# A change to a kernel

A Trainium2 kernel in raw Bass. Each change is traced through the code before it is run; then its result is given, and at the end why.

## The inputs

From the reference program:

~~~python
D_MODEL = 1024
BATCH = 1
SEQ = 512
DEPTH = 2
CHUNK = 64
N_MIXERS = 2
EPS = 1e-6
MLA_HEADS = 8
QK_NOPE = 128
QK_ROPE = 64
V_HEAD = 128
Q_LORA = 384
KV_LORA = 256
ROPE_THETA = 10000.0
Q_BLOCK = 128
SSM_WIDTH = D_MODEL
SSM_GROUP = 16
SSM_GROUPS = SSM_WIDTH // SSM_GROUP
SSM_STATE = 64
DT_MIN = 1e-3
DT_MAX = 1e-1
D_FF = 2816
CONV_W = 3
N_MLA_LAYERS = (DEPTH + 1) // 2
N_SSM_LAYERS = DEPTH // 2
kernel_name = "hybrid_mla_s5_convffn_stream_encoder"
~~~

The reference program's inputs, by name, type and shape:

~~~text
x: float32 [1, 512, 1024]
positions: int32 [1, 512]
mla_w_a: float32 [1, 1024, 704]
mla_g_q: float32 [1, 384]
mla_g_kv: float32 [1, 256]
mla_w_uq: float32 [1, 384, 1536]
mla_w_ukv: float32 [1, 256, 2048]
mla_w_o: float32 [1, 1024, 1024]
ssm_w_in: float32 [1, 1024, 1024]
ssm_lambda_re: float32 [1, 64, 64]
ssm_lambda_im: float32 [1, 64, 64]
ssm_log_dt: float32 [1, 64]
ssm_b_re: float32 [1, 64, 64, 16]
ssm_b_im: float32 [1, 64, 64, 16]
ssm_c_re: float32 [1, 64, 16, 64]
ssm_c_im: float32 [1, 64, 16, 64]
ssm_d: float32 [1, 1024]
ssm_w_glu: float32 [1, 1024, 2048]
ffn_w_up: float32 [2, 1024, 5632]
ffn_conv_w: float32 [2, 3, 5632]
ffn_conv_b: float32 [2, 5632]
ffn_w_down: float32 [2, 2816, 1024]
g_mix: float32 [2, 1024]
g_ffn: float32 [2, 1024]
g_final: float32 [1024]
~~~

## The kernel

This version passes the check below. Parts that the changes do not touch are left out, as marked.

~~~python
from contextlib import ExitStack
import numpy as np
import concourse.bass as bass
from concourse import mybir
P = 128
D, S, DEPTH = 1024, 512, 2
KD = D // P
TT = S // P
EPS = 1e-6
CHUNK = 64
HEADS, NOPE, ROPE, VH = 8, 128, 64, 128
Q_LORA, KV_LORA = 384, 256
KQ, KKV = Q_LORA // P, KV_LORA // P
# ... lines 14 to 18 left out
G, PS, C = 64, 64, 16
NQ = G // 2
# ... lines 21 to 25 left out
RW = 2
RH = 3
# ... lines 28 to 38 left out
FR = mybir.dt.float32r
# ... lines 40 to 46 left out
BLOCKS = {n: b for n, b, _ in PHASES}
UNITS = {n: u for n, _, u in PHASES}
# ... lines 49 to 137 left out
def build(nc, d):
    ctx = ExitStack()
    with ctx:
# ... lines 141 to 149 left out
        def sem(name):
            return ctx.enter_context(nc.semaphore(name))
        X = keep("X", [P, KD, S])
# ... lines 153 to 159 left out
        RAW = [keep(f"RAW{i}", [P, 8 * P]) for i in range(RW)]
        WH = [keep(f"WH{i}", [P, 8 * P], FR) for i in range(RH)]
# ... lines 162 to 170 left out
        GAIN = keep("GAIN", [P, 5 * KD + KQ + KKV])
# ... lines 172 to 201 left out
        FIRST_CHUNKS, _ = place("FIRST_CHUNKS", [P, S], F32, attn_end - 2048)
        PT = [None, None]
        PT[1], _ = place("PT1", [P, TT, S], F32, stat_at)
        CT = [None, None]
        for i in range(2):
            CT[i], _ = place(f"CT{i}", [P, S], F32, q_at + 2048 * (6 + i))
        FB, _ = place("FB", [P, S], F32, q_at + 2048 * 5)
        SSKV, _ = place("SSKV", [P, S], F32, q_at + 2048 * 4)
        RAWR = [place(f"RAWR{i}", [P, S], F32, ah_at + 2048 * (5 + i))[0] for i in range(3)]
        TMP, COS, SIN = (place(n, [P, S], F32, al_at + 2048 * (5 + i))[0] for i, n in enumerate(("TMP", "COS", "SIN")))
        SWAPPED = (TMP, SQ[0])
        POSI, at = place("POSI", [P, P], I32, ql_at)
        NSIN, at = place("NSIN", [P, P], F32, at)
        POSF, at = place("POSF", [P, P], F32, at)
        KANG, at = place("KANG", [P, P], F32, at)
        TRIG = [None, None]
        TRIG[0], at = place("COSQ", [P, P], F32, at)
        TRIG[1], at = place("SINQ", [P, P], F32, at)
        WARM, _ = place("WARM", [P, S], F32, at)
        ET, at = place("ET", [P, NJ, 2, QJ, P], F32, A0)
        WC, at = place("WC", [P, NQ, NK], F32, at)
        WS, at = place("WS", [P, NQ, NK], F32, at)
        f0 = at
        Z, CV = [None, None], [None, None]
        for i in range(2):
            Z[i], at = place(f"Z{i}", [P, S + 2], F32, at)
            CV[i], at = place(f"CV{i}", [P, S], F32, at)
        SG, at = place("SG", [P, S], F32, at)
        HH, at = place("HH", [P, S], F32, at)
        OO = [None, None]
        for i in (1, 0):
            OO[i], at = place(f"OO{i}", [P, 2, QJ, C, LQ], F32, at)
        TA, at = place("TA", [P, QJ, C, LQ], F32, at)
        TB, at = place("TB", [P, QJ, C, LQ], F32, at)
        at = max(at, attn_end)
        PWR, at = place("PWR", [P, NQ, LQ + 1], F32, at)
        PWI, at = place("PWI", [P, NQ, LQ + 1], F32, at)
        CRE, at = place("CRE", [P, NQ, C], F32, at)
        CIN, at = place("CIN", [P, NQ, C], F32, at)
        bbr_at = at
        BBR, at = place("BBR", [P, NQ, C], F32, at)
        BBI, at = place("BBI", [P, NQ, C], F32, at)
        BBK, at = place("BBK", [P, 2, QJ, 2 * C], F32, at)
        gm_at = at
        PT[0], _ = place("PT0", [P, TT, S], F32, gm_at)
        for i in range(TT - 1):
            PR_[i], _ = place(f"P{i}", [P, (i + 1) * P], F32, gm_at + 2048 * (i + 1))
        GM, at = place("GM", [P, 2, QJ, C, LQ], F32, at)
        BRE, _ = place("BRE", [P, NQ, C], F32, gm_at)
        BIM, _ = place("BIM", [P, NQ, C], F32, gm_at + 2048)
        KP, at = place("KP", [P, C, 2 * LQ - 1], F32, at)
        KT, at = place("KT", [P, LQ, C * LQ], F32, at)
        QX = [place(f"QX{i}", [P, S], FR, a)[0] for i, a in enumerate((bbr_at, bbr_at + 2048, at, diag_at))]
        U2, XR, XI, UB, Y2, YB, RT = ([None, None] for _ in range(7))
        U2 = [None] * 3
        TM, O2 = [None] * NJ, [None] * NJ
        at = f0
        for i in range(2):
            TM[i], at = place(f"TM{i}", [P, 2 * QJ, C * LQ], F32, at)
            O2[i], at = place(f"O2{i}", [P, 2, QJ, C * LQ], F32, at)
        for j, i in ((3, 0), (5, 1), (7, 0)):
            TM[j], O2[j] = TM[i], O2[i]
        for j in (2, 4, 6):
            TM[j], _ = place(f"TM{j}", [P, 2 * QJ, C * LQ], F32, ah_at + 2048 * j)
            O2[j], _ = place(f"O2{j}", [P, 2, QJ, C * LQ], F32, al_at + 2048 * j)
        for i in range(3):
            U2[i], at = place(f"U2{i}", [P, 2 * QJ, NK], F32, at)
        for i in range(2):
            XR[i], at = place(f"XR{i}", [P, QJ, NK + 1], F32, at)
            XI[i], at = place(f"XI{i}", [P, QJ, NK + 1], F32, at)
            UB[i], at = place(f"UB{i}", [P, LQ, NK], F32, at)
            Y2[i], at = place(f"Y2{i}", [P, 2 * QJ, NK], F32, at)
            YB[i], at = place(f"YB{i}", [P, LQ, NK], F32, at)
            RT[i], at = place(f"RT{i}", [P, QJ, NK], F32, at)
        SA, at = place("SA", [P, 2, QJ * NK], F32, at)
        SB, at = place("SB", [P, 2, QJ * NK], F32, at)
        SE, at = place("SE", [P, 2, QJ * NK], F32, at)
        VAL, _ = place("VAL", [P, S], F32, A0)
        SIG, _ = place("SIG", [P, S], F32, A0 + 2048)
        bank = [ctx.enter_context(nc.psum_tensor(f"bank{i}", [P, S], F32)) for i in range(8)]
        OD = nc.dram_tensor("od_scratch", (NJ, P, 2, QJ * C * LQ), F32, kind="Internal").ap()
        KD_ = nc.dram_tensor("kd_scratch", (NJ, P, LQ, C * LQ), F32, kind="Internal").ap()
        UD = nc.dram_tensor("ud_scratch", (NJ, P, LQ, NK), F32, kind="Internal").ap()
        TD = nc.dram_tensor("td_scratch", (3, P, P), F32, kind="Internal").ap()
        YD = nc.dram_tensor("yd_scratch", (NJ, P, LQ, NK), F32, kind="Internal").ap()
        s_raw = [sem(f"raw{i}_loaded") for i in range(RW)]
        s_hi, s_lo, s_mm, s_ev = sem("w_hi"), sem("w_lo"), sem("block_done"), sem("bank_read")
        s_rawh, s_hih, s_loh = [sem("raw0_half"), sem("raw1_half")], sem("w_hi_half"), sem("w_lo_half")
        s_thi, s_act = sem("tile_hi"), sem("tile_lo")
        s_sq, s_ss = sem("squared"), sem("sq_summed")
        s_st, s_std, s_dg, s_bc, s_rstd = sem("stat"), sem("std"), sem("diag"), sem("bcast"), sem("rstd")
        s_x = [sem(f"x{k}_loaded") for k in range(KD)]
        s_par, s_tab, s_pos, s_const = sem("gain_loaded"), sem("tables_loaded"), sem("pos_loaded"), sem("const_made")
        s_sml, s_ang, s_trig = sem("lambda_loaded"), sem("angles"), sem("trig")
        s_ra, s_cs, s_tdw, s_tdr = sem("rotary_angles"), sem("rotary_trig"), sem("trig_written"), sem("trig_spread")
        s_tv, s_fb, s_un, s_uh = sem("latent_squares"), sem("factor_copied"), sem("unit_done"), sem("unit_hi")
        s_read = {"kq": sem("kq_read"), "v": sem("v_read"), "r": sem("rope_read")}
        s_rq, s_rh, s_qr = sem("rope_turned"), sem("rope_hi"), sem("rope_halves")
        s_fc, s_mk, s_qx = sem("first_chunks_loaded"), sem("mask_rows"), [sem(f"QX{i}_copied") for i in range(4)]
        s_den, s_b, s_bb, s_neg = sem("ssm_den"), sem("B_loaded"), sem("B_made"), sem("C_negated")
        s_swp = [sem("even_halves_swapped"), sem("odd_halves_swapped")]
        s_sc, s_mx, s_p, s_pn, s_pt, s_ptc, s_pv = (sem(n) for n in (
            "scores", "row_max", "exps", "probs", "probs_t", "probs_t_copied", "pv"))
        s_c, s_cv, s_sg, s_h = (sem(n) for n in ("tap2", "conv", "gate", "hidden"))
        s_spar, s_pw, s_wk, s_wcs = sem("s5_loaded"), sem("powers"), sem("turn_powers"), sem("turns")
        s_O, s_G, s_bbk, s_et, s_etc = sem("O"), sem("G"), sem("BBK"), sem("ET"), sem("ET_copied")
        s_kp, s_k0, s_kt, s_kw, s_ow = sem("KP"), sem("K0"), sem("KT"), sem("kd_written"), sem("od_written")
        s_tmr, s_or = [sem(f"TM{j}_loaded") for j in range(NJ)], [sem(f"O{j}_loaded") for j in range(NJ)]
        s_uw, s_ur = sem("ud_written"), [sem(f"U{i}_loaded") for i in range(3)]
        s_rt, s_E, s_X, s_Y, s_g = sem("RT"), sem("E"), sem("states"), sem("Y"), sem("gelu")
        s_yw, s_yr = [sem("even_yd_written"), sem("odd_yd_written")], [sem("YB0_loaded"), sem("YB1_loaded")]
        s_sig = sem("sigmoid")
        s_fin, s_out = sem("final"), sem("out_written")
        s_lh, s_xh, s_sqh, s_ssh, s_mh, s_sdh, s_rch, s_bch, s_xg = (sem(n) for n in (
            "last_block_half", "last_x_half", "last_square_half", "sums_half", "stat_half", "final_std_half", "factor_half",
            "factor_spread_half", "x_weighted"))
        HALF = (slice(0, S // 2), slice(S // 2, S))
        SPARE = {FIRST["glu"] + 3: KD - 2, FIRST["glu"] + 4: KD - 4}
        def w_hi(b):
            if b in SPARE:
                return GH[:, SPARE[b]:SPARE[b] + 2, :].rearrange("p a s -> p (a s)")
            return WH[b % RH][:]
        def w_lo(b):
            if b in SPARE:
                return GL[:, SPARE[b]:SPARE[b] + 2, :].rearrange("p a s -> p (a s)")
            return WL[b % RH][:]
        COLUMN_TILES = (slice(0, 64), slice(64, 128))
        PARTS = ((0, 3), (3, 5), (5, 7), (7, 8))
        LAST3 = range(KD - 3, KD)
        LAST = {(j, h): (BANK[NBLOCKS - KD + j] if h == 0 else 6 if j == KD - 3 else BANK[NBLOCKS - KD + j - 1])
                for j in LAST3 for h in range(2)}
        HALF_W = (slice(0, 4 * P), slice(4 * P, 8 * P))
        block = ctx.enter_context(nc.Block())
        def gain(kind, k):
            g0 = {"mix0": 0, "mix1": KD, "ffn0": 2 * KD, "ffn1": 3 * KD, "final": 4 * KD,
                  "q": 5 * KD, "kv": 5 * KD + KQ}[kind]
            return GAIN[:, g0 + k:g0 + k + 1]
        def span(name):
            return range(FIRST[name], FIRST[name] + BLOCKS[name])
        def cmaj(dram):
            return bass.AP(dram.tensor, dram.offset, [[NK, P], [C * LQ * NK, GJ], [1, NK]])
        @block.sync
        def _(sp):
            def load(b):
                if b >= NBLOCKS:
                    return
                name = PHASE_OF[b]
                if b >= RW:
                    sp.wait_ge(s_lo, b - RW + 1)
                n = UNITS[name] * P
                sp.dma_start(RAW[b % RW][:, :n], d["w_" + name][b - FIRST[name]]).then_inc(s_raw[b % RW], 16)
            def load_half(b, h):
                sp.dma_start(RAW[b][:, HALF_W[h]], d["w_wa"][b][:, HALF_W[h]]).then_inc((s_rawh if h == 0 else s_raw)[b], 16)
# ... lines 355 to 363 stand in the diff
            load_half(0, 1)
            load_half(1, 1)
            for k in range(4, KD):
                x_in(k)
            load(2)
            for n in ("lr", "li", "ld"):
                sp.dma_start(small[n][:], d[n]).then_inc(s_sml, 16)
            load(3)
            for t, n in ((IDENT, "ident"), (CONV, "conv"), (DCOL, "dcol")):
                sp.dma_start(t[:], d[n]).then_inc(s_tab, 16)
            for c in range(TT):
                sp.dma_start(POSI[32 * c:32 * c + 32, :], d["pos"][P * c:P * c + P].partition_broadcast(32)).then_inc(s_pos, 16)
            sp.dma_start(INV[:], d["inv"]).then_inc(s_pos, 16)
            for t, n in ((CRE, "cre"), (CIN, "cim"), (MASK, "mask")):
                sp.dma_start(t[:], d[n]).then_inc(s_spar, 16)
            sp.dma_start(FIRST_CHUNKS[:], d["first_chunks"]).then_inc(s_fc, 16)
            def spill(j):
                sp.wait_ge(s_O, j + 1)
                sp.dma_start(OD[j], OO[j % 2][:].rearrange("p r q c s -> p r (q c s)")).then_inc(s_ow, 16)
            def lags(j):
                sp.wait_ge(s_kt, j + 1)
                sp.dma_start(KD_[j], KT[:]).then_inc(s_kw, 16)
            def tables():
                for n, t in enumerate((TRIG[0], TRIG[1], NSIN)):
                    sp.wait_ge(s_cs, n + 1)
                    sp.dma_start(TD[n], t[:]).then_inc(s_tdw, 16)
                sp.wait_ge(s_tdw, 16 * 3)
                for t in (COS, SIN):
                    for a in range(0, P, 32):
                        n = 0 if t is COS else 2 if a % 64 == 0 else 1
                        sp.dma_start(t[a:a + 32, :].rearrange("f (c p) -> f c p", c=TT),
                                     TD[n].rearrange("(c f) p -> f c p", c=TT)).then_inc(s_tdr, 16)
            def swap(k):
                if k == 0:
                    sp.wait_ge(s_ev, WA_READ[5])
                else:
                    sp.wait_ge(s_read["r"], k)
                if k == 1:
                    sp.wait_ge(s_ss, KD + 5)
                if k >= 2:
                    sp.wait_ge(s_rq, k - 1)
                for r0 in range(0, P, 32):
                    r1 = r0 + 32 if r0 % 64 == 0 else r0 - 32
                    sp.dma_start(SWAPPED[k % 2][r0:r0 + 32, :], RAWR[k % 3][r1:r1 + 32, :]).then_inc(s_swp[k % 2], 16)
            def rope_copy(h):
                rows = slice(64 * (h % 2), 64 * (h % 2) + 64)
                sp.wait_ge(s_mk, 2)
                sp.wait_ge(s_rh, h // 2 + 2)
                if h >= 4:
                    sp.wait_ge(s_sc, 4 * (h - 4) + 4)
                sp.dma_start(QX[h % 4][rows, :].bitcast(F32), QRS[rows, h, :].bitcast(F32)).then_inc(s_qx[h % 4], 16)
            ROPE_COPY_AT = {FIRST["wo"]: (1,), FIRST["wo"] + 1: (2, 3, 4, 5), FIRST["wo"] + 2: (6, 7)}
            for b in range(4, FIRST["win"] + 4):
                load(b)
                if b == FIRST["uq"]:
                    tables()
                if b in SWAP_AT:
                    swap(SWAP_AT[b])
                for h in ROPE_COPY_AT.get(b, ()):
                    rope_copy(h)
                if b == FIRST["wo"] + 5:
                    sp.wait_ge(s_pv, HEADS)
                    for t, n in ((BRE, "bre"), (BIM, "bim")):
                        sp.dma_start(t[:], d[n]).then_inc(s_b, 16)
                if b in SPILL_AT:
                    what, j = SPILL_AT[b]
                    if what == "O":
                        spill(j)
                    else:
                        lags(j)
            def u_out(j):
                sp.wait_ge(s_ev, nth(FIRST["win"] + j))
                sp.dma_start(UD[j], UB[j % 2][:]).then_inc(s_uw, 16)
            def u_in(j):
                if j >= 3:
                    sp.wait_ge(s_Y, j - 2)
                sp.wait_ge(s_uw, 16 * (j + 1))
                sp.dma_start(U2[j % 3][:], cmaj(UD[j])).then_inc(s_ur[j % 3], 16)
            def y_in(j):
                if j >= 2:
                    sp.wait_ge(s_act, TILE0["y"] + j - 1)
                sp.wait_ge(s_yw[j % 2], 16 * (j // 2 + 1))
                sp.dma_start(YB[j % 2][:], YD[j]).then_inc(s_yr[j % 2], 16)
            def lags_in(j):
                k = KD_[j]
                sp.wait_ge(s_kw, 16 * (j + 1))
                if j in PLACE_FREE:
                    sp.wait_ge(s_Y, PLACE_FREE[j])
                sp.dma_start(TM[j][:], bass.AP(k.tensor, k.offset, [[C * LQ, P], [C * LQ * P, GJ], [1, C * LQ]])
                             ).then_inc(s_tmr[j], 16)
            sp.wait_ge(s_act, TILE0["h02"] + THIRDS[2][1])
            for j in (0, 1, 6):
                lags_in(j)
            load(FIRST["win"] + 4)
            sp.wait_ge(s_mm, nth(FIRST["win"] - 1))
            lags_in(2)
            for t in range(NJ):
                u_out(t)
                u_in(t)
                if t >= 3:
                    y_in(t - 3)
                load(FIRST["win"] + 5 + t)
                if t in LAGS_AT:
                    lags_in(LAGS_AT[t])
            for j in range(NJ - 3, NJ):
                y_in(j)
            for b in range(FIRST["win"] + 5 + NJ, NBLOCKS):
                load(b)
            for h in range(2):
                for i, (k, e) in enumerate(PARTS[:-1] if h == 1 else PARTS):
                    sp.wait_ge(s_fin, len(PARTS) * h + i + 1)
                    sp.dma_start(d["out"][k:e, :, HALF[h]].rearrange("k p s -> p k s"), X[:, k:e, HALF[h]]
                                 ).then_inc(s_out, 16)
            sp.wait_ge(s_out, 16 * 2 * len(PARTS))
        @block.scalar
        def _(act):
            act_ = nc.scalar.activation
            def hi(b):
                if b >= NBLOCKS:
                    return
                n = UNITS[PHASE_OF[b]] * P
                act.wait_ge(s_raw[b % RW], 16 * (b // RW + 1))
                if b in SPARE:
                    act.wait_ge(s_mm, nth(FIRST["win"] + NJ - 1))
                elif b >= RH and PHASE_OF[b - RH] in ("ukv", "uq"):
                    act.wait_ge(s_un, UNIT_END[b - RH])
                elif b >= RH:
                    act.wait_ge(s_mm, nth(b - RH))
                act_(w_hi(b)[:, :n], RAW[b % RW][:, :n], ACT.Copy).then_inc(s_hi, 1)
            def std(norm):
                act.wait_ge(s_st, NORMS.index(norm) + 1)
                if norm in ("kv", "q"):
                    act.wait_ge(s_tv, NORMS.index(norm))
                act_(STD[:], MSQ[:] if norm in ("kv", "q") else bank[2][:, 0:TT], ACT.Sqrt, bias=EPST[:, 0:1],
                     scale=1.0 / WIDTH.get(norm, D)).then_inc(s_std, 1)
            def square(src, dst, key, j):
                act_(dst[:], src, ACT.Square).then_inc(s_sq, 1)
            sm = small
            def x_hi(k):
                act.wait_ge(s_x[k], 16)
                act_(GH[:, k, :], X[:, k, :], ACT.Identity, scale=gain("mix0", k)).then_inc(s_thi, 1)
            def x_square(k):
                if k >= 2:
                    act.wait_ge(s_ss, k - 1)
                square(X[:, k, :], SQ[k % 2], "x", k)
            def latent_square(b, j, used):
                act.wait_ge(s_mm, nth(b))
                act.wait_ge(s_ss, used)
                square(bank[BANK[b]][:], SQ[j], "c", b)
            def latent_hi(b, j):
                act.wait_ge(s_ev, WA_READ[b])
                act_(AH[:, b, :], CT[j][:], ACT.Copy).then_inc(s_thi, 1)
            def factor(norm, dst):
                act.wait_ge(s_bc, NORMS.index(norm) + 1)
                act_(dst[:], bank[3][:], ACT.Copy).then_inc(s_fb, 1)
# ... lines 519 to 525 stand in the diff
                if k == 1:
                    hi_half(1, 0)
                if k == 3:
                    hi_half(0, 1)
                    hi_half(1, 1)
            for k in range(2):
                x_square(k)
            hi(2)
            for k in range(2, 6):
                x_square(k)
            hi(3)
            for k in range(6, KD):
                x_square(k)
            act.wait_ge(s_sml, 16 * 3)
            act_(sm["dt"][:], sm["ld"][:], ACT.Exp).then_inc(s_trig, 1)
            latent_square(0, 0, KD)
            latent_square(1, 1, KD)
            act.wait_ge(s_ang, 1)
            act_(sm["mag"][:], sm["ldt"][:], ACT.Exp).then_inc(s_trig, 1)
            act.wait_ge(s_const, 1)
            std("x")
            hi(4)
            hi(5)
            latent_square(2, 0, KD + KKV)
            factor("x", RSTD)
            std("kv")
            hi(6)
            latent_square(3, 1, KD + KKV)
            factor("kv", FB)
            latent_hi(0, 0)
            latent_hi(1, 1)
            hi(7)
            latent_square(4, 0, KD + KKV + 1)
            std("q")
            hi(8)
            for n in range(2):
                act.wait_ge(s_ra, n + 1)
                act_(TRIG[n][:], TRIG[n][:], ACT.Sin).then_inc(s_cs, 1)
            act.wait_ge(s_cs, 2)
            act_(NSIN[:], TRIG[1][:], ACT.Copy, scale=-1.0).then_inc(s_cs, 1)
            for n, t in enumerate((sm["cs"], sm["sn"])):
                act.wait_ge(s_ang, n + 2)
                act_(t[:], t[:], ACT.Sin).then_inc(s_trig, 1)
            def unit_hi(u):
                kind, i = unit_kind(u)
                act.wait_ge(s_un, u + 1)
                src = bank[UNIT_BANK[u]][:]
                if kind == "k":
                    act_(KH[:, i, :], src, ACT.Copy).then_inc(s_uh, 1)
                elif kind == "n":
                    act_(QH[:, i, :], src, ACT.Copy).then_inc(s_uh, 1)
                elif kind == "v":
                    b, t = i // TT, i % TT
                    act_(V[:, t, 512 * b:512 * b + 512], src, ACT.Copy).then_inc(s_read["v"], 1)
                else:
                    if i >= 2:
                        act.wait_ge(s_qr, i - 1)
                    act_(RAWR[(i + 1) % 3][:], src, ACT.Copy).then_inc(s_read["r"], 1)
            def key_rope_hi():
                act.wait_ge(s_rq, 1)
                act_(KR1[:], RAWR[0][:], ACT.Copy).then_inc(s_rh, 1)
            def rope_hi(r, parts=(0, 1)):
                act.wait_ge(s_rq, r + 2)
                t = RAWR[(r + 1) % 3]
                if 0 in parts:
                    act_(QRS[0:64, 2 * r, :], t[0:64, :], ACT.Copy)
                if 1 in parts:
                    act_(QRS[64:128, 2 * r + 1, :], t[64:128, :], ACT.Copy).then_inc(s_rh, 1)
            unit_hi(0)
            unit_hi(1)
            factor("q", FB)
            unit_hi(2)
            latent_hi(2, 0)
            unit_hi(3)
            unit_hi(4)
            latent_hi(3, 1)
            unit_hi(5)
# ... lines 603 to 646 left out
            def hi_part(b, h):
                act.wait_ge(s_raw[b % RW], 16 * (b // RW + 1))
                act.wait_ge(s_un, UNIT_END[b - RH])
                m = act_(WH[b % RH][:, HALF_W[h]], RAW[b % RW][:, HALF_W[h]], ACT.Copy)
                if h == 1:
                    m.then_inc(s_hi, 1)
# ... lines 653 to 677 left out
            def next_tile(key, kind, j, b):
                act.wait_ge(s_ev, nth(b))
                if kind != "final":
                    act_(GH[:, j, :], X[:, j, :], ACT.Identity, scale=gain(kind, j)).then_inc(s_thi, 1)
                square(X[:, j, :], SQ[j % 2], key, j)
                if kind == "final":
                    act_(X[:, j, :], X[:, j, :], ACT.Identity, scale=gain(kind, j)).then_inc(s_xg, 1)
# ... lines 685 to 765 left out
            def final_squares(h):
                for i, j in enumerate(LAST3):
# ... lines 768 to 772 left out
                    act_(SQ[j % 2][:, HALF[h]], X[:, j, HALF[h]], ACT.Square).then_inc(s_sqh, 1)
                    if j < KD - 1:
                        act_(X[:, j, HALF[h]], X[:, j, HALF[h]], ACT.Identity, scale=gain("final", j)).then_inc(s_xg, 1)
# ... lines 776 to 819 left out
            y_tile(NJ - 1)
            for i in range(KD):
                b = FIRST["glu"] + 2 * i + 1
                for p in range(2):
                    act.wait_ge(s_mm, nth(b - 1 + p))
                    if b - 1 + p + RH not in SPARE:
                        hi(b - 1 + p + RH)
                if i > 0:
                    act.wait_ge(s_ev, nth(b - 2))
                act_(SIG[:], bank[BANK[b]][:], ACT.Sigmoid).then_inc(s_sig, 1)
                next_tile("n_glu", "ffn1", i, b)
            ffn(1, ("n_glu", "n_dn12", "final"))
            act_(STD[:], STD[:], ACT.Sqrt)
            for h in range(2):
                final_squares(h)
                final_std(h)
            k, e = PARTS[-1]
            act.wait_ge(s_fin, 2 * len(PARTS))
            nc.scalar.dma_start(d["out"][k:e, :, HALF[1]].rearrange("k p s -> p k s"), X[:, k:e, HALF[1]]).then_inc(s_out, 16)
        @block.vector
        def _(dve):
            v = nc.vector
            def lo(b):
                if b >= NBLOCKS:
                    return
                n = UNITS[PHASE_OF[b]] * P
                dve.wait_ge(s_hi, b + 1)
                v.tensor_tensor(w_lo(b)[:, :n], RAW[b % RW][:, :n], w_hi(b)[:, :n].bitcast(F32),
                                ALU.subtract).then_inc(s_lo, 1)
            def add_square(key, j, ss=None, first=False):
                ss = ss or SS
                n = SQ0[key] + j
                dve.wait_ge(s_sq, n + 1)
                if first:
                    v.tensor_copy(ss[:], SQ[j % 2][:]).then_inc(s_ss, 1)
                else:
                    dve.wait_ge(s_ss, n)
                    v.tensor_tensor(ss[:], ss[:], SQ[j % 2][:], ALU.add).then_inc(s_ss, 1)
            def rstd_cols(norm, col):
                dve.wait_ge(s_std, NORMS.index(norm) + 1)
                v.reciprocal(col[:], STD[:])
                v.drain()
                if norm in ("kv", "q"):
                    v.scalar_tensor_tensor(out=col[:], in0=col[:], scalar=SCALE if norm == "q" else 1.0, in1=RX[:],
                                           op0=ALU.mult, op1=ALU.mult)
                    v.drain()
                for t in range(TT):
                    m = v.tensor_scalar(DIAG[:, t, :], IDENT[:], col[:, t:t + 1], None, ALU.mult)
                m.then_inc(s_dg, 1)
            def rstd_copy(norm, dst):
                dve.wait_ge(s_bc, NORMS.index(norm) + 1)
                v.tensor_copy(dst[:], bank[3][:]).then_inc(s_rstd, 1)
                v.drain()
            def rstd(norm, dst, col):
                dve.wait_ge(s_std, NORMS.index(norm) + 1)
                v.reciprocal(col[:], STD[:]).then_inc(s_dg, 1)
                rstd_copy(norm, dst)
            v.memset(ONES[:], 1.0)
            v.memset(EPST[:], EPS)
            v.memset(WARM[:], 0.0).then_inc(s_const, 1)
            v.memset(KR2[0][64:128, :].bitcast(F32), 0.0)
            def rotary_angles(dst, cosine):
                v.tensor_scalar(KANG[:], POSF[:], 1.0 / TWO_PI, 0.25 if cosine else 0.0, ALU.mult, ALU.add)
                v.drain()
                v.tensor_scalar(KANG[:], KANG[:], MAGIC, MAGIC, ALU.add, ALU.subtract)
                v.drain()
                src = POSF
                for part in (PI_1, PI_2, PI_3):
                    v.scalar_tensor_tensor(out=dst[:], in0=KANG[:], scalar=-part, in1=src[:], op0=ALU.mult, op1=ALU.add)
                    v.drain()
                    src = dst
                if cosine:
                    v.tensor_scalar(dst[:], dst[:], np.pi / 2, None, ALU.add)
                    v.drain()
                v.tensor_scalar(dst[:], dst[:], PI_IN, -PI_IN, ALU.min, ALU.max).then_inc(s_ra, 1)
            def x_lo(k):
                dve.wait_ge(s_thi, k + 1)
                v.scalar_tensor_tensor(out=GL[:, k, :], in0=X[:, k, :], scalar=gain("mix0", k),
                                       in1=GH[:, k, :].bitcast(F32), op0=ALU.mult, op1=ALU.subtract).then_inc(s_act, 1)
            def lo_half(b, h):
# ... lines 900 to 905 stand in the diff
                x_lo(k)
                if k == 1:
                    lo_half(1, 0)
                if k == 3:
                    lo_half(0, 1)
                    lo_half(1, 1)
            for k in range(2):
                add_square("x", k, first=(k == 0))
            lo(2)
            for k in range(2, 6):
                add_square("x", k)
            lo(3)
            for k in range(6, KD):
                add_square("x", k)
            def latent(b, j, factor):
                g = gain("kv", b) if b < KKV else gain("q", b - KKV)
                dve.wait_ge(s_fb, factor)
                if b >= KKV:
                    dve.wait_ge(s_act, TILE0["c"] + b - 1)
                v.scalar_tensor_tensor(out=CT[j][:], in0=bank[BANK[b]][:], scalar=g, in1=FB[:],
                                       op0=ALU.mult, op1=ALU.mult).then_inc(s_ev, 1)
            def latent_lo(b, j):
                dve.wait_ge(s_thi, TILE0["c"] + b + 1)
                v.tensor_tensor(AL[:, b, :], CT[j][:], AH[:, b, :].bitcast(F32), ALU.subtract).then_inc(s_act, 1)
            def mean_square(norm):
                c0 = TT * NORMS.index(norm)
                dve.wait_ge(s_st, NORMS.index(norm) + 1)
                v.tensor_tensor(MSQ[:], bank[2][:, c0:c0 + TT], RX[:], ALU.mult)
                v.drain()
                v.tensor_tensor(MSQ[:], MSQ[:], RX[:], ALU.mult).then_inc(s_tv, 1)
            dve.wait_ge(s_sq, KD + KKV)
            v.tensor_tensor(SSKV[:], SQ[0][:], SQ[1][:], ALU.add).then_inc(s_ss, 2)
            dve.wait_ge(s_tab, 16 * 3)
            rstd_cols("x", RX)
            lo(4)
            dve.wait_ge(s_pos, 16 * 5)
            v.tensor_copy(POSF[:], POSI[:])
            v.drain()
            v.tensor_scalar(POSF[:], POSF[:], INV[:, 0:1], None, ALU.mult)
            v.drain()
            lo(5)
            mean_square("kv")
            add_square("c", KKV, first=True)
            rstd_cols("kv", RCOL)
            rotary_angles(TRIG[0], True)
            lo(6)
            add_square("c", KKV + 1)
            latent(0, 0, 2)
            latent(1, 1, 2)
            latent_lo(0, 0)
            latent_lo(1, 1)
            lo(7)
            dve.wait_ge(s_sq, SQ0["c"] + 5)
            dve.wait_ge(s_ss, KD + 4)
            v.tensor_tensor(SS[:], SS[:], SQ[0][:], ALU.add).then_inc(s_ss, 1)
            rotary_angles(TRIG[1], False)
            mean_square("q")
            rstd_cols("q", RCOL)
            lo(8)
            dve.wait_ge(s_ang, 4)
            v.reciprocal(small["rden"][:], small["t3"][:]).then_inc(s_den, 1)
            def unit_lo(u):
                kind, i = unit_kind(u)
                hi_, lo_ = (KH, KL) if kind == "k" else (QH, QL)
                dve.wait_ge(s_uh, UNIT_READ[u][1])
                v.tensor_tensor(lo_[:, i, :], bank[UNIT_BANK[u]][:], hi_[:, i, :].bitcast(F32),
                                ALU.subtract).then_inc(s_read["kq"], 1)
            def turned(k, parts=(0, 1, 2)):
                t = SWAPPED[k % 2]
                if 0 in parts:
                    dve.wait_ge(s_swp[k % 2], 64 * (k // 2 + 1))
                    v.tensor_tensor(t[:], t[:], SIN[:], ALU.mult)
                if 1 in parts:
                    v.tensor_tensor(RAWR[k % 3][:], RAWR[k % 3][:], COS[:], ALU.mult)
                if 2 in parts:
                    v.drain()
                    v.tensor_tensor(RAWR[k % 3][:], RAWR[k % 3][:], t[:], ALU.add).then_inc(s_rq, 1)
# ... lines 983 to 996 left out
            def lo_part(b, h):
                dve.wait_ge(s_hi, b + 1)
                m = v.tensor_tensor(WL[b % RH][:, HALF_W[h]], RAW[b % RW][:, HALF_W[h]],
                                    WH[b % RH][:, HALF_W[h]].bitcast(F32), ALU.subtract)
# ... lines 1001 to 1035 left out
            def row_max(n):
# ... lines 1037 to 1042 left out
                v.tensor_reduce(MX[:, n:n + 1], bank[2 + n % 3][:, :N], AX.X, ALU.max, negate=True).then_inc(s_mx, 1)
# ... lines 1044 to 1089 left out
            def next_tile(key, kind, j, first=False):
                if kind != "final":
                    dve.wait_ge(s_thi, TILE0[key] + j + 1)
                    v.scalar_tensor_tensor(out=GL[:, j, :], in0=X[:, j, :], scalar=gain(kind, j),
# ... lines 1094 to 1096 left out
            def add_x(b, j):
                v.tensor_tensor(X[:, j, :], bank[BANK[b]][:], X[:, j, :], ALU.add).then_inc(s_ev, 1)
# ... lines 1099 to 1251 left out
            def final_add(j, h):
                dve.wait_ge(s_lh, 3 * h + j - (KD - 3) + 1)
                v.tensor_tensor(X[:, j, HALF[h]], bank[LAST[j, h]][:, HALF[h]], X[:, j, HALF[h]], ALU.add).then_inc(s_xh, 1)
# ... lines 1255 to 1263 left out
            def final_scale(h, parts):
                dve.wait_ge(s_bch, h + 1)
                dve.wait_ge(s_xg, KD - 3 + 2 * h + 2)
                for k, e in parts:
                    factor = bank[3 + 2 * h][:, HALF[h]]
                    if e == KD:
                        v.scalar_tensor_tensor(out=X[:, k, HALF[h]], in0=X[:, k, HALF[h]], scalar=gain("final", k),
                                               in1=factor, op0=ALU.mult, op1=ALU.mult).then_inc(s_fin, 1)
                    else:
                        v.tensor_tensor(X[:, k:e, HALF[h]], X[:, k:e, HALF[h]],
# ... lines 1274 to 1341 left out
            for i in range(KD):
# ... lines 1343 to 1352 left out
                x = X[:, i, :].rearrange("p (k s) -> p s k", s=LQ)
# ... lines 1354 to 1379 left out
        def _(pool):
# ... lines 1381 to 1446 left out
            for _ in range(2):
# ... lines 1448 to 1493 left out
            pool.wait_ge(s_et, NJ)
            pool.wait_ge(s_act, TILE0["h02"] + THIRDS[2][1])
            for j in (0, 1, 6):
                fetch(j)
            pool.wait_ge(s_mm, nth(FIRST["win"] - 1))
            fetch(2)
            pool.wait_ge(s_ur[2], 16)
            fetch(4)
            for j in (3, 5, 7):
                pool.wait_ge(s_Y, PLACE_FREE[j])
                fetch(j)
        @block.tensor
        def _(pe):
            mm = nc.tensor.matmul
            def unit(b, u, hi_, lo_, k, start, stop, out=None):
                out = bank[BANK[b]][:] if out is None else out
                wh, wl = w_hi(b)[:, u * P:(u + 1) * P], w_lo(b)[:, u * P:(u + 1) * P]
                mm(out, wh, hi_[:, k, :], start=start, stop=False)
                mm(out, wh, lo_[:, k, :], start=False, stop=False)
                return mm(out, wl, hi_[:, k, :], start=False, stop=stop)
            def ready(b):
                pe.wait_ge(s_lo, b + 1)
                if bank_free(b) > 0:
                    pe.wait_ge(s_ev, bank_free(b))
            def stats(norm, ss=None):
                ss = ss or SS
                c0 = {"kv": TT, "q": 2 * TT}.get(norm, 0)
                pe.wait_ge(s_ss, SQ_END[norm])
                for t in range(TT):
                    for r0 in range(0, P, 32):
                        m = mm(bank[2][r0:r0 + 32, c0 + t:c0 + t + 1], ss[:, t * P + r0:t * P + r0 + 32], ONES[:, 0:1],
                               start=True, stop=True)
                m.then_inc(s_st, 1)
            def spread_column(out, t):
                return mm(out[:, t * P:(t + 1) * P], RCOL[:, t:t + 1].broadcast_to([P, P]), IDENT[:], start=True, stop=True)
            def bcast(norm):
                pe.wait_ge(s_dg, NORMS.index(norm) + 1)
                if norm.startswith("n_"):
                    for t in range(TT):
                        m = spread_column(bank[3], t)
                    m.then_inc(s_bc, 1)
                    return
                mm(bank[3][:], ONES[:], DIAG[:].rearrange("p a b -> p (a b)"), start=True, stop=True).then_inc(s_bc, 1)
            def first_pair(name, tile0, n, hi_, lo_, norm=None, ahead=0):
                B = FIRST[name]
                ready(B)
                if name == "wo":
                    pe.wait_ge(s_act, tile0 + HEADS - 1)
                for k in range(n - 1):
                    if name != "wo":
                        pe.wait_ge(s_act, tile0 + k + 1)
                    unit(B, k, hi_, lo_, k, k == 0, False)
                def second(k):
                    if k == 0:
                        ready(B + 1)
                    return unit(B + 1, k, hi_, lo_, k, k == 0, k == n - 1)
                for k in range(ahead):
                    second(k)
                pe.wait_ge(s_act, tile0 + n)
                unit(B, n - 1, hi_, lo_, n - 1, False, True).then_inc(s_mm, 1)
                if norm:
                    stats(norm)
                for k in range(ahead, n):
                    m = second(k)
                    if name == "win" and k == ahead:
                        bcast(norm)
                m.then_inc(s_mm, 1)
                if norm:
                    ready(B + 2)
                    for k in range(n):
                        if name != "win" and k == 2:
                            bcast(norm)
                        m = unit(B + 2, k, hi_, lo_, k, k == 0, k == n - 1)
                    m.then_inc(s_mm, 1)
            def whole(b, n, hi_, lo_):
                ready(b)
                for k in range(n):
# ... lines 1571 to 1577 stand in the diff
                    pe.wait_ge(s_loh, b + 1)
                elif 0 in ks or (4 in ks and b < 2):
                    ready(b)
                for k in ks:
                    if b == 0:
                        pe.wait_ge(s_act, TILE0["x"] + k + 1)
                    m = unit(b, k, GH, GL, k, k == 0, k == KD - 1)
                if KD - 1 in ks:
                    m.then_inc(s_mm, 1)
            some(0, range(0, 2))
            some(1, range(0, 2))
            for k in range(2, KD):
                some(0, (k,))
                some(1, (k,))
            some(2, range(0, 8))
            some(3, (0,))
            stats("x")
            some(3, (1, 2, 3, 4))
            pe.wait_ge(s_std, 1)
            stats("kv", SSKV)
            some(3, (5, 6, 7))
            bcast("x")
            some(4, range(0, 6))
            pe.wait_ge(s_fb, 1)
            bcast("kv")
            some(4, (6, 7))
            some(5, range(0, 8))
            pe.wait_ge(s_tv, 1)
            stats("q")
            def unit_free(u):
                before = [w for w in range(u) if UNIT_BANK[w] == UNIT_BANK[u]]
                if before:
                    kind, n = UNIT_READ[before[-1]]
                    pe.wait_ge(s_read[kind], n)
                elif UNIT_BANK[u] == 4:
                    pe.wait_ge(s_ev, WA_READ[4])
                else:
                    pe.wait_ge(s_ev, WA_READ[{0: 0, 1: 1, 5: 5}[UNIT_BANK[u]]])
            def project(u):
                kind, i = unit_kind(u)
                out = bank[UNIT_BANK[u]][:]
                unit_free(u)
                if kind == "k":
                    b = FIRST["ukv"] + 2 * (i // 4)
                    pe.wait_ge(s_lo, b + 1)
                    if u == 0:
                        pe.wait_ge(s_act, TILE0["c"] + KKV)
                    for k in range(KKV):
                        m = unit(b, KKV * (i % 4) + k, AH, AL, k, k == 0, k == KKV - 1, out)
                elif kind == "v":
                    b, t = FIRST["ukv"] + 2 * (i // TT) + 1, i % TT
                    pe.wait_ge(s_lo, b + 1)
                    ts = slice(t * P, (t + 1) * P)
                    for k in range(KKV):
                        wh, wl = (w[b % RH][:, 512 * k:512 * k + 512] for w in (WH, WL))
                        mm(out, AH[:, k, ts], wh, start=(k == 0), stop=False)
                        mm(out, AH[:, k, ts], wl, start=False, stop=False)
                        m = mm(out, AL[:, k, ts], wh, start=False, stop=(k == KKV - 1))
                else:
                    c = u - 2 * HEADS
                    b = FIRST["uq"] + c // 2
                    pe.wait_ge(s_lo, b + 1)
                    if c == 0:
                        pe.wait_ge(s_act, TILE0["c"] + KKV + KQ)
                    for k in range(KQ):
                        m = unit(b, KQ * (c % 2) + k, AH, AL, KKV + k, k == 0, k == KQ - 1, out)
                m.then_inc(s_un, 1)
            project(0)
            project(1)
            pe.wait_ge(s_fb, 2)
            bcast("q")
            for u in range(2, 9):
                project(u)
            project(9)
            for u in range(10, 2 * HEADS):
                project(u)
            for u in range(2 * HEADS, 24):
# ... lines 1655 to 1775 left out
            def last_half(j, h, ks):
# ... lines 1777 to 1779 left out
                for k in ks:
                    wh, wl = (w[b % RH][:, k * P:(k + 1) * P] for w in (WH, WL))
# ... lines 1782 to 1898 left out
def kernel(**inp):
# ... lines 1900 to 1916 left out
    put("gain", np.concatenate([cols(a["g_mix"][0]), cols(a["g_mix"][1]), cols(a["g_ffn"][0]), cols(a["g_ffn"][1]),
# ... lines 1918 to 1962 left out
~~~

## The check

Each version is built for the chip and then run in the instruction-level simulator with its race detector on. The run must end, and the outputs must be finite and agree with the reference within bounds. A version can fail by a data race, a semaphore race, a deadlock, NaN or inf, wrong values, a read of memory that it has not written, or a refusal by the build. The simulator fills memory that was never written with NaN and refuses most reads of bytes that still belong to an earlier tile.

## Change 1, to the kernel above

~~~diff
--- before.py
+++ after.py
@@ -355,9 +355,6 @@
             def x_in(k):
                 sp.dma_start(X[:, k, :], d["x"][k]).then_inc(s_x[k], 16)
             load_half(0, 0)
-            x_in(0)
-            sp.dma_start(GAIN[:], d["gain"]).then_inc(s_par, 16)
-            x_in(1)
             load_half(1, 0)
             x_in(2)
             x_in(3)
@@ -519,7 +516,9 @@
             def hi_half(b, h):
                 act.wait_ge((s_rawh if h == 0 else s_raw)[b], 16)
                 act_(WH[b][:, HALF_W[h]], RAW[b][:, HALF_W[h]], ACT.Copy).then_inc(s_hih if h == 0 else s_hi, 1)
-            hi_half(0, 0)
+            nc.scalar.dma_start(X[:, 0, :], d["x"][0]).then_inc(s_x[0], 16)
+            nc.scalar.dma_start(GAIN[:], d["gain"]).then_inc(s_par, 16)
+            nc.scalar.dma_start(X[:, 1, :], d["x"][1]).then_inc(s_x[1], 16)
             act.wait_ge(s_par, 16)
             for k in range(KD):
                 x_hi(k)
@@ -900,6 +899,8 @@
                 dve.wait_ge(s_hih if h == 0 else s_hi, b + 1)
                 v.tensor_tensor(WL[b][:, HALF_W[h]], RAW[b][:, HALF_W[h]], WH[b][:, HALF_W[h]].bitcast(F32),
                                 ALU.subtract).then_inc(s_loh if h == 0 else s_lo, 1)
+            dve.wait_ge(s_rawh[0], 16)
+            v.tensor_copy(WH[0][:, HALF_W[0]], RAW[0][:, HALF_W[0]]).then_inc(s_hih, 1)
             lo_half(0, 0)
             dve.wait_ge(s_par, 16)
             for k in range(KD):
@@ -1571,7 +1572,7 @@
                     m = unit(b, k, hi_, lo_, k, k == 0, k == n - 1)
                 m.then_inc(s_mm, 1)
             pe.wait_ge(s_const, 1)
-            for _ in range(4):
+            for _ in range(3):
                 mm(bank[3][:], ONES[:], WARM[:], start=True, stop=True)
             def some(b, ks):
                 if 0 in ks and b < 2:
~~~

### Trace

1. Hunks in diff order.
 - SP: drops `x_in(0)`, the GAIN load and `x_in(1)` (X tiles 0 and 1, GAIN; s_x[0], s_par, s_x[1]).
 - ACT: drops `hi_half(0, 0)`, which wrote WH[0] half 0 and incremented s_hih, and issues those three loads from its own queue.
 - DVE: adds a wait on `s_rawh[0]` and a `tensor_copy` from RAW[0] to WH[0], half 0, that increments s_hih.
 - PE: warm-up matmuls into bank 3 go from 4 to 3.

2. Do the moved loads still arrive under the right names? `nc.scalar.dma_start(X[:, 0, :], d["x"][0]).then_inc(s_x[0], 16)` has the same destination, source and semaphore as `x_in(0)`. The same holds for GAIN with s_par and for X tile 1 with s_x[1]. SP keeps x_in(2), x_in(3) and 4 to 7, so each s_x[k] still gets exactly one increment of 16. The Trainium skill's DMA page lets ACT issue plain HWDGE copies. ACT issues all three before `act.wait_ge(s_par, 16)`, so its waits cannot block the loads. Each load has its own semaphore, so completion order does not matter. This closes.

3. Does the warm-up loop carry a count? Its matmuls increment nothing, use start=True and stop=True, and bank 3 is later written with start=True in `bcast`. One fewer changes no value and no wait.

4. Is the new copy legal? It reads F32 SBUF and writes an FR SBUF tile. `tensor_copy` is a single-input VectorE operation, and the output dtype is the tile's own, as it was for the ACT copy. Source and destination start at partition 0. RAW[0] half 0 is filled by `load_half(0, 0)`, which increments s_rawh[0] by 16, and the copy waits for 16. Its bytes are therefore present.

5. Are the buffers reused safely? RAW[0] is reloaded by load(2), which waits s_lo >= 1. That increment comes from `lo_half(0, 1)`, which follows the copy and `lo_half(0, 0)` on DVE. WH[0] half 1 is still written by ACT through `hi_half(0, 1)`, which is disjoint from half 0. PE waits on s_loh, which only DVE increments. The buffers close, provided the wait inside lo_half(0, 0) really covers the copy.

6. Does that wait cover the copy? The line is `dve.wait_ge(s_hih if h == 0 else s_hi, b + 1)`, so lo_half(0, 0) waits s_hih >= 1. In the printed lines s_hih is incremented by two instructions: the DVE copy for block 0 and `hi_half(1, 0)` on ACT for block 1. Before the change both were ACT activations in program order, block 0 first, so value 1 meant block 0 and value 2 meant both.

7. Does anything order ACT's increment after DVE's? ACT reaches hi_half(1, 0) after x_hi(0) and x_hi(1). The waits on that path are s_par, s_x[0], s_x[1] and s_rawh[1], all incremented by DMAs. None depends on a DVE instruction.
 DVE's copy waits on s_rawh[0] alone. SP issues load_half(0, 0) before load_half(1, 0), but the Trainium skill's DMA page says completion is not FIFO per issuing engine. The arrival of block 1's half does not prove that DVE's copy of block 0's half has run.

8. Trips by value. Expected schedule: the DVE copy takes s_hih to 1, lo_half(0, 0) runs, ACT takes it to 2, and lo_half(1, 0) passes its wait for 2. Other permitted schedule: ACT's hi_half(1, 0) takes s_hih to 1 first. The wait in lo_half(0, 0) then passes while the copy of WH[0] half 0 is unfinished, and the subtraction reads WH[0].
 Could same-engine order rescue it? The skill's VectorE page states that the drain between two instructions does not make a same-engine read-after-write safe, and no `v.drain()` stands between the copy and lo_half(0, 0). The semaphore is the only guard, and either engine can meet it.

9. Is the later wait sound? For lo_half(1, 0) the value 2 needs both increments, so no ambiguity is left there. The ambiguity is confined to value 1.

10. Weighing. No wait cycle appears, and the loads and operands are sound. In the likely timing ACT needs GAIN, two X tiles and two activations before its increment, so DVE would probably come first and the values would be right. The order is still unproved: one wait, s_hih >= 1, can be met by increments from two unordered engines. The read of WH[0] as a data race is a consequence of that. The forecast is that the race detector reports a semaphore race on s_hih.

Verdict before the run: it fails with a semaphore race (chance of passing: 11 in 100).

### Result

The version failed with a semaphore race.

~~~text
SemaphoreRace: Activation (I-798) increments semaphore 108:w_hi_half from 1 to 2 and is not ordered after DVE (I-2603)'s wait for it >= 1, which can be met by DVE (I-2601) (incremented it to 1) and also by this update: on hardware the wait may pass after either.
~~~

## Trying a fix

Trace steps 6 to 8 found it: the message's DVE I-2601 is the copy, its wait for `w_hi_half` >= 1 stands in `lo_half(0, 0)`, and Activation I-798 is `hi_half(1, 0)`. Here each engine gets its own semaphore; an ACT wait would hold ACT behind DVE.

~~~diff
--- before.py
+++ after.py
@@ -288,4 +288,5 @@
         s_hi, s_lo, s_mm, s_ev = sem("w_hi"), sem("w_lo"), sem("block_done"), sem("bank_read")
         s_rawh, s_hih, s_loh = [sem("raw0_half"), sem("raw1_half")], sem("w_hi_half"), sem("w_lo_half")
+        s_w0h = sem("w0_hi_half")
         s_thi, s_act = sem("tile_hi"), sem("tile_lo")
         s_sq, s_ss = sem("squared"), sem("sq_summed")
@@ -897,9 +898,9 @@
                                        in1=GH[:, k, :].bitcast(F32), op0=ALU.mult, op1=ALU.subtract).then_inc(s_act, 1)
             def lo_half(b, h):
-                dve.wait_ge(s_hih if h == 0 else s_hi, b + 1)
+                dve.wait_ge((s_w0h, s_hih)[b] if h == 0 else s_hi, 1 if h == 0 else b + 1)
                 v.tensor_tensor(WL[b][:, HALF_W[h]], RAW[b][:, HALF_W[h]], WH[b][:, HALF_W[h]].bitcast(F32),
                                 ALU.subtract).then_inc(s_loh if h == 0 else s_lo, 1)
             dve.wait_ge(s_rawh[0], 16)
-            v.tensor_copy(WH[0][:, HALF_W[0]], RAW[0][:, HALF_W[0]]).then_inc(s_hih, 1)
+            v.tensor_copy(WH[0][:, HALF_W[0]], RAW[0][:, HALF_W[0]]).then_inc(s_w0h, 1)
             lo_half(0, 0)
             dve.wait_ge(s_par, 16)
~~~

`lo_half(0, 0)` now waits for `s_w0h`, raised only by the copy, and `lo_half(1, 0)` waits for `s_hih` >= 1, raised only by ACT's `hi_half(1, 0)`. The second halves keep `s_hi` with `b + 1`. PE still reads behind `s_loh`. One more semaphore is taken; the printed declarations leave room for it. The remaining risk is a left-out user of `s_hih` or a second fault in the change, both of which look unlikely. Chance of passing: 90 in 100.

The patched version passed the check.

The pass confirms that the separate semaphore removes the reported race; the patched version was not run on a chip. The patch cures the fault: each first-half wait now has one producer, and no edge between ACT and DVE is added. It keeps every hunk of the change and gives up one more semaphore. The moved loads and the shorter warm-up passed along with it, but no run tested either alone.

## Why change 1 failed

The rule that decides the case: an increment that a wait did not count races with it when it could also meet that wait in place of the increments counted and is ordered neither after the wait nor after the increments that the wait counted. In the passing kernel both increments of `s_hih` came from ACT in program order, `hi_half(0, 0)` and then `hi_half(1, 0)`, so a count of 1 could only mean block 0.

The result on a chip could be wrong: if ACT's increment came first, the subtraction could read `WH[0]` before the copy had landed. That order was not run.

The trace in hindsight. The forecast before the first run was right. Steps 6 and 7 decided it, and the message names the pair they found. Step 8's expected schedule matches the run, in which DVE counted first and ACT second; its other schedule, with ACT first, was not run. Step 9 also holds for the failing version: its wait for 2 needs both increments. In the patched version that wait is for 1 and counts ACT alone. The moved loads of step 2 and the shorter warm-up of step 3 stand unchanged there, and the copy of step 4 changes only its semaphore.

To carry over. When one of several increments of a counting semaphore moves to another engine, check, for every wait on it, that each increment the wait does not count, moved or left behind, is ordered after the wait or after the increments that it counts.
